# A change to a kernel

A Trainium2 kernel in raw Bass. Each change is traced through the code before it is run; then its result is given, and at the end why.

## The inputs

From the reference program:

~~~python
D_MODEL = 1024
BATCH = 1
SEQ = 256
DEPTH = 1
N_MIXERS = 4
EPS = 1e-6
CONV_WIDTH = 31
HGRN_EXPAND = 128
HGRN_HEADS = D_MODEL // HGRN_EXPAND
HGRN_CHUNK = 64
POOL_WINDOWS = (2, 4, 8, 16)
POOL_GROUPS = len(POOL_WINDOWS)
POOL_DIM = D_MODEL // POOL_GROUPS
SB_HEADS = 16
SB_HEAD_DIM = D_MODEL // SB_HEADS
SB_BLOCK = 128
MOE_GROUPS = 4
MOE_EXPERTS_PER_GROUP = 8
MOE_EXPERTS = MOE_GROUPS * MOE_EXPERTS_PER_GROUP
MOE_TOP_K = 2
MOE_HIDDEN = D_MODEL // 2
MOE_BLOCK = 128
DEPTH_2 = 2
N_A = DEPTH_2 // 2
N_B = DEPTH_2 - N_A
H_A = 16
NOPE_A = 64
ROPE_A = 32
V_A = 64
Q_LORA = 768
KV_LORA = 256
WIDTH_A = H_A * V_A
QBLOCK = 128
H_B = 16
HD_B = 64
WIDTH_B = H_B * HD_B
MOBA_BLOCK = 256
MOBA_TOPK = 3
QCHUNK = 8
THETA = 10000.0
LN_EPS = 1e-5
RMS_EPS = 1e-6
ALPHA = (2 * DEPTH_2) ** 0.25
BETA = (8 * DEPTH_2) ** (-0.25)
_drawn_inputs = setup_inputs
def setup_inputs(seed=0):
    out = dict(first_inputs(seed))
    for name, value in second_inputs(seed + 1).items():
        if name != "x":
            out[name + "_2"] = value
    return out
def setup_inputs(seed=0):
    import zlib
    import numpy as np
    out = dict(_drawn_inputs(seed))
    spreads = {}
    factors = {'ada_b': 3.007,
     'norm_mix_g': 5.403,
     'conv_b_in': 8.0,
     'conv_b_dw': 7.356,
     'conv_ln_g': 4.909,
     'conv_ln_b': 6.692,
     'moe_b_rg': 8.0,
     'moe_b_re': 8.0,
     'mla_q_norm_2': 8.0,
     'mla_kv_norm_2': 8.0}
    for name, (base, spread) in spreads.items():
        noise = np.random.default_rng([zlib.crc32(name.encode()), seed]).standard_normal(out[name].shape)
        drawn = base * np.exp(spread * noise) if base else spread * noise
        out[name] = __import__('jax').numpy.asarray(drawn.astype(out[name].dtype))
    for name, factor in factors.items():
        out[name] = (out[name] * factor).astype(out[name].dtype)
    return out
~~~

## The kernel

This version passes the check below. Parts that the changes do not touch are left out, as marked.

~~~python
from contextlib import ExitStack
import numpy as np
import concourse.bass as bass
from concourse import mybir
ALU = mybir.AluOpType
ACT = mybir.ActivationFunctionType
F32 = mybir.dt.float32
I32 = mybir.dt.int32
AX = mybir.AxisListType
P = 128
T = 256
NT = T // P
D = 1024
KD = D // P
TAPS = 31
EXPERTS = 32
GROUPS = 4
PER_GROUP = EXPERTS // GROUPS
CHOICES = GROUPS + EXPERTS
HIDDEN = 512
KF = HIDDEN // P
SLOTS_A = 2 * T
WIN = 64
# ... lines 24 to 29 left out
HEADS = 16
NOPE, ROPE = 64, 32
QK = NOPE + ROPE
HD = 64
KQ = 768 // P
KKV = 256 // P
SCALE_A = QK ** -0.5
# ... lines 37 to 42 left out
PEELED = EXPERTS - LOOPS * BODY
# ... lines 44 to 46 left out
SUMS = 3
LAST = KD - 1
PE_ORDER = (0, 1, 2, 3, 4, LAST, 5, 6)
DIAGS = 8
# ... lines 51 to 57 stand in the diff
R_STRICT, R_IOTA = 0, P
R_IOTA32 = R_IOTA
R_IOTA2 = P + SLOTS_A
R_COLS = 2 * P + SLOTS_A
A_MASK, A_COS, A_SIN = 0, T, 2 * T
A_COLS = 3 * T
# ... lines 64 to 73 left out
def two_blocks(nc, A, out):
    with ExitStack() as ctx:
        def sb(name, shape, dt=F32):
            return ctx.enter_context(nc.sbuf_tensor(name, shape, dt))
        sems = {}
        def sem(name):
            if name not in sems:
                sems[name] = ctx.enter_context(nc.semaphore(name))
            return sems[name]
        R0 = RING * SLOT
        R = R0 + KD * T
# ... lines 85 to 91 left out
        ps = [ctx.enter_context(nc.psum_tensor(f"bank{i}", [P, 512], F32)) for i in range(8)]
# ... lines 93 to 137 left out
        cq = area(R, KQ + KKV, T)
# ... lines 139 to 144 left out
        raw = area(R + 6144, 4, 2 * T)
        prob = area(R + 8192, 4, 3 * P)
        prob_t = area(R + 9728, 4, 3 * P)
        ac = arena[:, R + 11264:R + 11264 + A_COLS]
# ... lines 149 to 157 left out
        x_rows = area(R, NT, D)
        affine = area((RING_C + 1) * SLOT, 4, D)
        stats = area(R + 12312, NT, 20)
        def slot(s, k=KD, n=512):
            return arena[:, s * SLOT:s * SLOT + k * n].rearrange("p (k n) -> p k n", k=k)
        use, fills, reads = {}, [0] * 8, [0] * 8
        def plan(name, b, readers=1, counted=1):
            use[name] = (b, fills[b], reads[b], reads[b] + readers)
            fills[b] += counted
            reads[b] += readers
# ... lines 168 to 180 left out
        plan("mean1", 4, readers=0)
# ... lines 182 to 184 left out
        for g, banks in enumerate(((2, 3), (4, 7), (0, 0))):
            for t in range(NT):
                plan(("tok", t, g), banks[t], counted=int(t == 1 or g < 2), readers=0)
# ... lines 188 to 194 left out
        for j in range(KD):
            plan(("first", j), 1 + j % 7)
        for half in range(2):
# ... lines 198 to 200 left out
        for n in range(4):
            plan(("acc", n), 4 + n, readers=2, counted=0)
        plan("ms3", 5)
        for j in range(KQ + KKV):
            plan(("cq", j), j % 4)
# ... lines 206 to 208 left out
        for j in range(KD):
            plan(("gate", 0, j), j % 4)
        for t in range(NT):
# ... lines 212 to 220 stand in the diff
                    for j in range(KD):
                        plan(("raw", n, j), (j + 2) % 4, readers=2)
                    for w in range(KD if n else NT):
# ... lines 224 to 226 left out
            if layer == 0:
                for t in range(NT):
                    for half in range(2):
                        plan(("rows", t, half), 6 + half)
            for i in range(HEADS):
# ... lines 232 to 238 left out
            for t in range(NT):
                for half in range(2):
                    if layer == 0:
                        plan(("back", t, half), 4 + 2 * t + half, readers=4)
        def may_fill(pe, name):
            b, _, before, _ = use[name]
            if before:
                pe.wait_ge(sem(f"bank{b}_read"), before)
            return ps[b]
        def filled(eng, name):
            b, n, _, _ = use[name]
            eng.wait_ge(sem(f"bank{b}_full"), n + 1)
            return ps[b]
        def full(name):
            return sem(f"bank{use[name][0]}_full")
        def read(name):
            return sem(f"bank{use[name][0]}_read")
        def moved(eng, name):
            b, _, _, after = use[name]
            eng.wait_ge(sem(f"bank{b}_read"), after)
        def partly_moved(eng, name, n):
            b, _, before, _ = use[name]
# ... lines 261 to 271 left out
        def chunk(name, s, parts, last):
            chunks.append((name, s, parts, last))
        order = [("ada", i) for i in range(4)] + [("glu", i) for i in range(4)] \
            + [("ada", i) for i in range(4, 10)] + [("proj1", 0), ("proj1", 1), ("ada", 10), ("ada", 11)]
        for i, (kind, n) in enumerate(order):
# ... lines 277 to 279 left out
            elif kind == "glu":
# ... lines 281 to 301 left out
        for kind, w in (("kv", A["w_kv"]), ("in", A["w_in_b"])):
            for n in range(4):
                s = next_c()
                if n < 2:
                    last = ("raw", int(kind == "in"), 4 * n + 3)
                else:
                    last = ("v2", 1, n - 2) if kind == "kv" else ("gate", 1, 4 * n - 5)
# ... lines 309 to 321 left out
        def arrived(eng, name):
            eng.wait_ge(sem(f"slot{place[name]}"), landed[name])
            return place[name]
# ... lines 325 to 338 left out
        def _(sp):
            def load(i):
                _, s, parts, _ = chunks[i]
                for dst, src in parts:
                    sp.dma_start(dst, src).then_inc(sem(f"slot{s}"), 16)
# ... lines 344 to 346 left out
            for i in range(CHUNKS_A):
                if i >= RING:
                    filled(sp, chunks[i - RING][3])
                if chunks[i][0] in (("ada", 3), ("glu", 0)):
# ... lines 351 to 355 left out
                    sp.dma_start(arena[:, s * SLOT + half:(s + 1) * SLOT], src[:, half:SLOT]) \
                        .then_inc(sem(f"slot{s}"), 16)
                else:
                    load(i)
            def load_matrix(e, b, m):
                s = 3 * b + m
                src = expert_w[m][bass.ds(e, 1)].rearrange("e p n -> p (e n)")
                sp.dma_start(whole(s), src).then_inc(sem(f"slot{s}"), 16)
# ... lines 364 to 382 left out
            last, b = EXPERTS - 1, PEELED - 1
            sp.wait_ge(gu_full, last - BODY + 1)
            half = SLOT // 2
            for lo in (0, half):
                for m in range(2):
                    s = 3 * b + m
                    src = expert_w[m][last:last + 1].rearrange("e p n -> p (e n)")
                    sp.dma_start(arena[:, s * SLOT + lo:s * SLOT + lo + half], src[:, lo:lo + half]) \
                        .then_inc(sem(f"slot{s}" if lo else f"last_upper{m}"), 16)
            sp.wait_ge(y_full, last - BODY)
# ... lines 393 to 426 left out
        def _(pool):
# ... lines 428 to 468 left out
            def first_window(e):
# ... lines 470 to 472 left out
                for t in range(NT):
                    ins = pool.tensor_scalar(weighted[e][:, t, :], rc[:, R_IOTA2:R_IOTA2 + P], own[:, e, t:t + 1],
                                             own[:, e, NT + t:NT + t + 1], ALU.is_equal, ALU.mult)
                ins.then_inc(win_ready, 1)
# ... lines 477 to 498 left out
            def add_squares(ready, base, first, n):
                for k in range(1, n):
# ... lines 501 to 503 left out
                    pool.tensor_tensor(sq2[:, first, :], sq2[:, first, :], sq2[:, first + k, :], ALU.add) \
# ... lines 505 to 507 left out
            add_squares("squared5", 0, 0, KQ)
            add_squares("squared5", KQ, KQ, KKV)
            pool.wait_ge(sem("krope_ready"), 1)
# ... lines 511 to 520 stand in the diff
                pool.tensor_scalar(prob[:, b, 0:P], prob[:, b, 0:P], srec[:, b, 0:1], 0.0, ALU.mult, ALU.add)
# ... lines 522 to 527 stand in the diff
                    partly_moved(pool, ("raw", n, j), 1)
                    if n == j == 0:
                        pool.wait_ge(sem("moba_in"), 16)
                    pool.tensor_tensor(raw_b[:, j, :], raw_b[:, j, :], ac[:, A_COS:A_COS + T], ALU.mult) \
# ... lines 532 to 536 left out
            for i in range(2):
                for t in range(NT):
                    if i:
                        pool.wait_ge(sem("rows_scaled"), t + 1)
                    pool.tensor_tensor(x_rows[:, t, :], x_rows[:, t, :], affine[:, i, :], ALU.add if i else ALU.mult) \
                        .then_inc(sem("rows_shifted" if i else "rows_scaled"), 1)
            for i in range(HEADS):
                scale_probs(HEADS + i)
            for t in range(NT):
                x = x_rows[:, t, SPLIT:D]
# ... lines 547 to 554 left out
        def _(act):
# ... lines 556 to 566 left out
            def ada_row(i, at, n):
                bank = filled(act, ("ada", i))
                act.activation(rows_of(i)[:, at * P:(at + n) * P], bank[:, 0:n * P], ACT.Copy) \
# ... lines 570 to 586 left out
            def convolved(j):
                act.wait_ge(sem("sums_used"), j + 1)
                bank = ps[use[("conv", j)][0]]
                act.activation(y[:, j, :], bank[:, 0:T], ACT.Copy).then_inc(read(("conv", j)), 1)
            made = [0]
            def products(j, first, last):
                moved(act, ("glu_a", j))
                for i in range(first, min(last, POOL_TAPS[j])):
# ... lines 595 to 616 left out
            act.activation(y[:, LAST, :], bank[:, 0:T], ACT.Copy).then_inc(read("late"), 1)
# ... lines 618 to 630 left out
            def tok_bank(eng, t, g):
                lo, hi = TOK_GROUPS[g]
# ... lines 633 to 643 left out
            for g in range(3):
                lo, hi = TOK_GROUPS[g]
# ... lines 646 to 654 left out
            for j in range(KD):
                name = ("first", j)
# ... lines 657 to 667 left out
            def move_turned(full_sem, n, b, done):
                act.wait_ge(full_sem, n)
                act.activation(turned_e[b], T_BANK[:, :], ACT.Copy).then_inc(done, 1)
# ... lines 671 to 695 left out
            for j in range(KD):
                partly_moved(act, ("acc", j // 2), j % 2 + 1)
                act.activation(x_raw[:, j, :], xT[:, j, :], ACT.Copy, scale=col("final_g", j)).then_inc(sem("x_raw"), 1)
            for j in range(KD):
                act.activation(sq2[:, j, :], xT[:, j, :], ACT.Square).then_inc(sem("squared3"), 1)
            act.dma_start(ac, A["k_mla"]).then_inc(sem("mla_in"), 16)
            act.dma_start(arena[:, R + 12352:R + 12352 + KD * ROPE], A["w_rope"][0]).then_inc(sem("wrope_in"), 16)
            norm_std("ms3", D, eps6)
            for j in range(KQ + KKV):
                moved(act, ("cq", j))
                act.activation(sq2[:, j, :], cq[:, j, :], ACT.Square).then_inc(sem("squared5"), 1)
            def latent_std(i, name):
                act.wait_ge(sem("latent_var"), i + 1)
                act.activation(std2, ps[use[name][0]][:, T:2 * T], ACT.Sqrt).then_inc(read(name), 1)
# ... lines 710 to 713 left out
            act.activation(raw[NOPE:QK, 3, 0:T], bank[NOPE:QK, 0:T], ACT.Copy).then_inc(read("krope"), 1)
# ... lines 715 to 718 left out
            for t in range(NT):
                name = ("v1", t, 0)
                bank = filled(act, name)
                act.activation(v[:, t, 0:512], bank[:, :], ACT.Copy).then_inc(read(name), 1)
            for g in range(HEADS // 4):
                name = ("kn", g)
# ... lines 725 to 742 stand in the diff
                            moved(act, ("s", layer, i))
                            act.activation(prob[:, b, 0:P], prob[:, b, 0:P], ACT.Exp, bias=smin[:, b, 0:1],
                                           scale=-1.0, accum_out=ssum[:, b, 0:1]).then_inc(sem("exp_done"), 1)
# ... lines 746 to 751 stand in the diff
                            bank = filled(act, name)
                            if i >= 4:
                                filled(act, ("o", layer, (i - 4) // 2))
                            act.activation(prob_t[:, i % 4, :], bank[:, 0:3 * P], ACT.Copy).then_inc(read(name), 1)
# ... lines 756 to 769 left out
            act.dma_start(ac[:, A_COS:A_COS + B_COLS], A["k_moba"]).then_inc(sem("moba_in"), 16)
            out_norm(0)
            for n in range(2):
                for j in range(KD):
                    name = ("raw", n, j)
# ... lines 775 to 777 left out
                    act.activation(raw_b[:, j, :], bank[:, 0:T], ACT.Copy).then_inc(read(name), 1)
                for w in range(KD if n else NT):
# ... lines 780 to 783 left out
                    else:
                        act.activation(v[:, w, 0:512], bank[:, :], ACT.Copy).then_inc(read(name), 1)
# ... lines 786 to 788 left out
        def _(pe):
            pe.sem_inc(t_full, C_T)
            pe.wait_ge(sem("consts_in"), 16)
            def total(name, src, tiles, ready):
                bank = may_fill(pe, name)
                for k in range(tiles):
                    ready(k)
                    mm = pe.matmul(bank[:, 0:T], ones, src[:, k, :], start=(k == 0), stop=(k == tiles - 1))
                mm.then_inc(full(name), 1)
            def project(name, w, lo, m, rhs, k0=0, n=T, at=0, part=0, tiles=KD, done=True, ready=None):
                bank = ps[use[name][0]]
                for k in range(tiles):
                    if ready:
                        ready(k)
                    mm = pe.matmul(bank[part:part + m, at:at + n], w[:, k, lo:lo + m], rhs[:, k0 + k, :],
                                   start=(k == 0), stop=(k == tiles - 1))
                if done:
                    mm.then_inc(full(name), 1)
            def ada(first, n):
                pe.wait_ge(sem("c_ready"), 1)
                bank = may_fill(pe, ("ada", first))
                if n == 2:
                    ws = [slot(arrived(pe, ("ada", first + i))) for i in range(n)]
# ... lines 812 to 816 left out
                    mm.then_inc(full(("ada", first)), 1)
# ... lines 818 to 831 left out
                mm.then_inc(full(("ada", first)), 1)
            def ada_columns(first, at, n, to):
# ... lines 834 to 838 left out
                mm.then_inc(full(("mod", first)), 1)
            for b in range(4, 8):
                pe.matmul(ps[b][:, 0:T], ones, consts[:, 0:T], start=True, stop=True).then_inc(sem("primed"), 1)
# ... lines 842 to 893 left out
            def add_to_mean(first, last):
# ... lines 895 to 899 left out
                if last == KD:
                    mm.then_inc(full("mean1"), 1)
# ... lines 902 to 919 left out
            def token_major(g):
                lo, hi = TOK_GROUPS[g]
                for t in range(NT):
# ... lines 923 to 928 left out
                    if g < 2 or t == 1:
                        mm.then_inc(full(("tok", t, g)), 1)
            def logits(first, last):
# ... lines 932 to 936 left out
                if last == KD:
                    mm.then_inc(full("logit_rows"), 1)
# ... lines 939 to 948 left out
            pe.matmul(bank[0:1, 0:CHOICES], ones[0:1, 0:1], brow[0:1, :], start=False, stop=True) \
                .then_inc(full("shift_row"), 1)
# ... lines 951 to 953 left out
            pe.matmul(bank[:, 0:CHOICES], ones[0:1, :], shift_row, start=True, stop=True).then_inc(full("shift_all"), 1)
# ... lines 955 to 965 left out
            mm.then_inc(full("logit"), 1)
# ... lines 967 to 977 left out
            pe.matmul(bank[:, 64:96], ones, picked[:, 1, :], start=False, stop=True).then_inc(full("rank"), 1)
            for j in range(KD):
# ... lines 980 to 987 left out
                mm.then_inc(full(name), 1)
            def gather(half):
                for j in range(KD):
# ... lines 991 to 996 left out
                    mm.then_inc(full(name), 1)
# ... lines 998 to 1006 left out
            def turn(b):
                for t in range(NT):
                    lo = KF * WIN + t * P
# ... lines 1010 to 1029 left out
            def begin(e, b, uses, first=False):
                if not first:
                    pe.wait_ge(win_ready, e + 1)
                def both():
                    pe.wait_ge(sem(f"slot{3 * b}"), uses(3 * b, 0))
                    pe.wait_ge(sem(f"slot{3 * b + 1}"), uses(3 * b + 1, 0))
# ... lines 1036 to 1047 left out
                gate_up(b, slot(3 * b + 1), slot(3 * b), ready).then_inc(gu_full, 1)
            def finish(e, b, uses, second=False, third=False):
                b1, b2 = (b - 1) % BODY, (b - 2) % BODY
                pe.wait_ge(hid_ready, e)
                turn(b1).then_inc(t_full, 1)
                if not second:
                    pe.wait_ge(y_moved, e - 1)
                    combine(b2, first=third)
                pe.wait_ge(sem(f"slot{3 * b1 + 2}"), uses(3 * b1 + 2, -1 if b == 0 else 0))
                pe.wait_ge(t_moved, e)
                down(b1, slot(3 * b1 + 2, KF, D)).then_inc(y_full, 1)
            def last_uses(s, back):
                return (LOOPS + 1 + back) * 16 + EXPERT_BASE[s]
            for e in range(BODY):
                begin(e, e, lambda s, back: EXPERT_BASE[s] + 16, first=e == 0)
# ... lines 1063 to 1079 left out
            with pe.If(more):
                with pe.Fori(0, 3 * EXPERTS) as n:
                    pe.wait_ge(sem("over_window"), n + 1)
                    gate_up(0, slot(1), slot(0)).then_inc(sem("over_gate_up"), 1)
                    pe.wait_ge(sem("over_hidden"), n + 1)
                    turn(0).then_inc(sem("over_turned"), 1)
                    pe.wait_ge(sem("over_turned_moved"), n + 1)
                    down(0, slot(2, KF, D)).then_inc(sem("over_down"), 1)
                    pe.wait_ge(sem("over_down_moved"), n + 1)
                    combine(0).then_inc(sem("over_done"), 1)
            def sum_of(name, at, added):
                bank = may_fill(pe, name)
                pe.wait_ge(sem("squares_added"), added)
                pe.matmul(bank[:, 0:T], ones, sq2[:, at, :], start=True, stop=True).then_inc(full(name), 1)
            for n in range(2):
                w = slot(arrived(pe, ("cq", n)))
                for j in range(4 * n, 4 * n + 4):
                    may_fill(pe, ("cq", j))
                    project(("cq", j), w, (j % 4) * P, P, x_raw,
# ... lines 1099 to 1101 left out
            sum_of("msq", 0, KD - 1 + KQ - 1)
            pe.wait_ge(sem("wrope_in"), 16)
            may_fill(pe, "krope")
            pe.wait_ge(sem("x_normed"), KD)
            project("krope", wrope, 0, ROPE, xT, part=NOPE)
            sum_of("mskv", KQ, KD - 1 + KQ - 1 + KKV - 1)
            for j in range(KD):
                if j % 4 == 0:
                    w = slot(arrived(pe, ("gate", 0, j // 4)))
                may_fill(pe, ("gate", 0, j))
                project(("gate", 0, j), w, (j % 4) * P, P, xT)
            w = slot(arrived(pe, "ukv"), KKV, 2048)
            wv = w.rearrange("p k (h c) -> p k h c", c=P)
            def values_a(t, n):
                name = ("v1", t, n)
                bank = may_fill(pe, name)
                for k in range(KKV):
                    pe.wait_ge(sem("latent_ready"), KQ + k + 1)
                    mm = pe.matmul(bank[:, :].rearrange("p (h c) -> p h c", c=HD), cq[:, KQ + k, t * P:(t + 1) * P],
                                   wv[:, k, 8 * n:8 * n + 8, NOPE:P], start=(k == 0), stop=(k == KKV - 1))
# ... lines 1122 to 1141 stand in the diff
                    for c in range(4):
# ... lines 1143 to 1148 stand in the diff
                    name = ("v2", t, 1)
                    bank = may_fill(pe, name) if k == 0 else ps[use[name][0]]
                    mm = pe.matmul(bank[:, :], xT[:, k, t * P:(t + 1) * P], w[:, k, :],
                                   start=(k == 0), stop=(k == KD - 1), skip_group_check=True)
                    if k == KD - 1:
                        mm.then_inc(full(name), 1)
            def to_rows(t, half):
                name = ("rows", t, half)
                bank = may_fill(pe, name)
                for j in range(4):
                    mm = pe.transpose(bank[:, j * P:(j + 1) * P], xT[:, 4 * half + j, t * P:(t + 1) * P], ident)
                mm.then_inc(full(name), 1)
            def out_part(layer, t, halves, ws, first, last):
                for half in halves:
                    name = ("out", layer, t, half)
                    bank = may_fill(pe, name) if first == 0 else ps[use[name][0]]
                    for k in range(first, last):
# ... lines 1166 to 1169 left out
                    if last == KD:
                        mm.then_inc(full(name), 1)
            def attention(layer, q_of, k_of, ready, fill):
                ws = [slot(place["wo", layer, half]) for half in range(2)]
                for n in range(PAIRS + 2):
                    if n < PAIRS:
                        ready(n)
                        names = [("s", layer, 2 * n + c) for c in range(2)]
                        banks = [may_fill(pe, name) for name in names]
                        for c in range(2):
                            pe.matmul(banks[c][:, 0:P], q_of(2 * n + c)[:, 0:P], k_of(2 * n + c)[:, 0:P],
                                      start=True, stop=True)
# ... lines 1182 to 1188 stand in the diff
                            for half in range(2):
                                arrived(pe, ("wo", layer, half))
                        out_part(layer, 0, range(2), ws, *OUT_PARTS[n])
                    if 1 <= n <= PAIRS:
                        for i in (2 * n - 2, 2 * n - 1):
                            name = ("pt", layer, i)
                            bank = may_fill(pe, name)
                            pe.wait_ge(sem("probs_ready"), HEADS * layer + i + 1)
# ... lines 1197 to 1199 left out
                            mm.then_inc(full(name), 1)
                    if n >= 2:
                        name = ("o", layer, n - 2)
                        bank = may_fill(pe, name)
# ... lines 1204 to 1215 left out
                        mm.then_inc(full(name), 1)
            def out_layer(layer):
                ws = [slot(place["wo", layer, half]) for half in range(2)]
                out_part(layer, 0, range(2), ws, OUT_PARTS[max(OUT_PARTS)][1], KD)
                for half in range(2):
                    out_part(layer, 1, (half,), ws, 0, KD)
                    if layer == 0:
                        if half:
                            w = slot(arrived(pe, ("kv", 0)))
                            for j in range(EARLY):
                                may_fill(pe, ("raw", 0, j))
                                project(("raw", 0, j), w, j * P, P, xT[:, :, 0:P], n=P, done=False,
                                        ready=(lambda k: partly_moved(pe, ("back", 0, k // 4), k % 4 + 1)) if j == 0 else None)
                        turn_back(half)
            def turn_back(t):
                pe.wait_ge(sem("row_normed"), t + 1)
                for half in range(2):
                    name = ("back", t, half)
                    bank = may_fill(pe, name)
                    for j in range(4):
                        mm = pe.transpose(bank[:, j * P:(j + 1) * P],
                                          x_rows[:, t, (4 * half + j) * P:(4 * half + j + 1) * P], ident)
                    mm.then_inc(full(name), 1)
            def ready_a(n):
                if n == 0:
                    pe.wait_ge(sem("krope_spread"), 1)
                    for g in range(HEADS // 4):
                        moved(pe, ("kn", g))
                    pe.wait_ge(sem("mla_in"), 16)
                    for t in range(NT):
                        moved(pe, ("v1", t, 0))
# ... lines 1247 to 1256 stand in the diff
                for t in range(NT):
                    partly_moved(pe, ("back", t, k // 4), k % 4 + 1)
            for n, kind in enumerate(("kv", "in")):
                for j in range(KD):
                    if j % 4 == 0:
                        w = slot(arrived(pe, (kind, j // 4)))
                    early = n == 0 and j < EARLY
                    if not early:
                        may_fill(pe, ("raw", n, j))
                    project(("raw", n, j), w, (j % 4) * P, P, xT[:, :, P:T] if early else xT,
                            n=P if early else T, at=P if early else 0, ready=layer_ready if n == j == 0 else None)
                if n == 0:
                    w = slot(arrived(pe, (kind, 2)))
                    for t in range(NT):
                        name = ("v2", t, 0)
                        bank = may_fill(pe, name)
# ... lines 1273 to 1275 left out
                        mm.then_inc(full(name), 1)
                    arrived(pe, (kind, 3))
                else:
                    for j in range(KD):
                        if j % 4 == 0:
                            w = slot(arrived(pe, (kind, 2 + j // 4)))
                        may_fill(pe, ("gate", 1, j))
# ... lines 1283 to 1288 left out
            attention(1, lambda i: qb[HD * (i % 2):HD * (i % 2) + HD, i // 2, :],
                      lambda i: kb[HD * (i % 2):HD * (i % 2) + HD, i // 2, :], ready_b,
                      lambda n: values_b(slot(place["kv", 3]), sum(VALUE_PARTS[:n]), VALUE_PARTS[n]))
            out_layer(1)
        @block.vector
        def _(dve):
            steps = [0]
            def then(ins):
                steps[0] += 1
                ins.then_inc(sem("vector_step"), 1)
# ... lines 1299 to 1307 left out
            def rstd_of(name):
                return inverse(name, ps[use[name][0]][:, T:2 * T])
# ... lines 1310 to 1349 left out
            def tap(j, i):
                to, w, side = ps[use[("conv", j)][0]][:, 0:T], PE_TAPS[j] + POOL_TAPS[j] + i, j % 2
                done = sem("tap_odd" if side else "tap_even")
                if i == 0:
# ... lines 1354 to 1357 left out
                    ins = dve.tensor_scalar(to, u[:, j, w:w + T], col("conv_w_dw", w * KD + j), col("conv_b_dw", j),
                                            ALU.mult, ALU.add)
                else:
                    dve.wait_ge(done, taps_done[side])
                    ins = dve.scalar_tensor_tensor(out=to, in0=u[:, j, w:w + T], scalar=col("conv_w_dw", w * KD + j),
                                                   in1=to, op0=ALU.mult, op1=ALU.add)
                if w == TAPS - 1:
                    ins.then_inc(sem("chain_odd" if side else "chain_even"), 1)
                else:
                    ins.then_inc(done, 1)
# ... lines 1368 to 1430 left out
            for t in range(NT):
                ins = dve.scalar_tensor_tensor(out=logit[:, t, :], in0=bank[:, t * 64:t * 64 + CHOICES],
                                               scalar=rstd_tok[:, t:t + 1], in1=shift_all, op0=ALU.mult, op1=ALU.add)
                if t == 0:
                    ins.then_inc(sem("first_logit"), 1)
            ins.then_inc(read("logit"), 1)
# ... lines 1437 to 1439 left out
            def first_max(values, n, most, flags, cand, picked):
                then(dve.tensor_reduce(most, values, AX.X, ALU.max))
                then(dve.tensor_tensor(flags, values, wide(most, n), ALU.is_equal))
                for t in range(NT):
                    ins = dve.scalar_tensor_tensor(out=cand[:, t, :], in0=flags[:, t, :], scalar=-64.0,
                                                   in1=iota32[:, 0:n], op0=ALU.mult, op1=ALU.add)
                    if t < NT - 1:
                        ins.then_inc(sem("first_half"), 1)
                        first[0] += 1
                then(ins)
                dve.wait_ge(sem("first_half"), first[0])
                then(dve.tensor_reduce(mn, cand, AX.X, ALU.min))
                then(dve.tensor_tensor(picked, cand, wide(mn, n), ALU.is_equal))
            first = [0]
# ... lines 1454 to 1529 left out
            for r in range(1, 4):
                lo = EXPERTS + 4 + EXPERTS * (r - 1)
# ... lines 1532 to 1570 left out
            def latent(j):
                bank = filled(dve, ("cq", j))
                dve.tensor_copy(cq[:, j, :], bank[:, 0:T]).then_inc(read(("cq", j)), 1)
# ... lines 1574 to 1578 left out
            dve.tensor_scalar(eps_var, ps[use["ms3"][0]][:, 0:T], EPS / D, EPS * EPS, ALU.mult, ALU.add) \
# ... lines 1580 to 1582 left out
            for j in range(2, KQ + KKV):
# ... lines 1584 to 1591 left out
            latent_var("msq", KQ * P)
            latent_var("mskv", KKV * P)
            rq = rstd_of("msq")
            for j in range(KQ):
                moved(dve, ("cq", j))
                dve.scalar_tensor_tensor(out=cq[:, j, :], in0=cq[:, j, :], scalar=col("mla_q_norm_2", j), in1=rq,
                                         op0=ALU.mult, op1=ALU.mult).then_inc(sem("latent_ready"), 1)
            rkv = rstd_of("mskv")
            for j in range(KKV):
                moved(dve, ("cq", KQ + j))
                dve.scalar_tensor_tensor(out=cq[:, KQ + j, :], in0=cq[:, KQ + j, :],
# ... lines 1603 to 1605 left out
            cosA = ac[NOPE:QK, A_COS:A_COS + T]
            sinA = ac[NOPE:QK, A_SIN:A_SIN + T]
            dve.wait_ge(sem("mla_in"), 16)
            moved(dve, "krope")
            k_raw, k_turn = raw[NOPE:QK, 3, 0:T], raw[NOPE:QK, 3, T:2 * T]
            then(dve.stream_shuffle(k_turn, k_raw, swap))
            then(dve.tensor_tensor(k_turn, k_turn, sinA, ALU.mult))
            then(dve.tensor_tensor(k_raw, k_raw, cosA, ALU.mult))
            dve.tensor_tensor(k_raw, k_raw, k_turn, ALU.add).then_inc(sem("krope_ready"), 1)
            for g in range(HEADS // 4):
                name = ("kn", g)
# ... lines 1617 to 1637 stand in the diff
                name = ("s", layer, i)
                bank = filled(dve, name)
                if i >= 4:
                    filled(dve, ("pt", layer, i - 4))
# ... lines 1642 to 1644 left out
                dve.wait_ge(sem("scores_part"), HEADS * layer + i + 1)
# ... lines 1646 to 1648 left out
            def attention(layer, scale):
                for n in range(PAIRS + 3):
                    if n < PAIRS:
                        lowest(layer, 2 * n, scale)
                    if 1 <= n <= PAIRS:
                        b = (2 * n - 2) % 4
                        dve.wait_ge(sem("exp_done"), 2 * (HEADS * layer + 2 * n))
                        dve.reciprocal(srec[:, b:b + 2, :].rearrange("p b t -> p (b t)"),
                                       ssum[:, b:b + 2, :].rearrange("p b t -> p (b t)")) \
                            .then_inc(sem("sum_inverse"), 1)
                    if n < PAIRS:
# ... lines 1660 to 1673 stand in the diff
                name = ("v2" if layer else "v1", t, 1)
                bank = filled(dve, name)
                dve.tensor_copy(v[:, t, 512:D], bank[:, :]).then_inc(read(name), 1)
# ... lines 1677 to 1681 left out
            def out_norm(layer):
                for t in range(NT):
                    for half in range(2):
                        name = ("out", layer, t, half)
                        if layer == 0:
                            moved(dve, ("rows", t, half))
                        elif half == 0:
# ... lines 1689 to 1692 left out
                        x = x_rows[:, t, half * 512:(half + 1) * 512]
# ... lines 1694 to 1700 left out
                    if layer == 0:
                        dve.wait_ge(sem("row_inverse"), t + 1)
                        dve.tensor_scalar(x_rows[:, t, :], x_rows[:, t, :], stats[:, t, 12:13],
                                          stats[:, t, 15:16], ALU.subtract, ALU.mult).then_inc(sem("row_normed"), 1)
                    else:
                        x = x_rows[:, t, 0:SPLIT]
# ... lines 1707 to 1723 left out
            for n in range(2):
                for j in range(KD):
                    name = ("raw", n, j)
                    bank = filled(dve, name)
                    partly_moved(dve, name, 1)
                    for lo in range(0, P, half_hd):
                        to = lo + half_hd if lo % HD == 0 else lo - half_hd
                        ins = dve.tensor_tensor(turned[to:to + half_hd, j, :], bank[lo:lo + half_hd, 0:T],
                                                ac[lo:lo + half_hd, A_SIN:A_SIN + T], ALU.mult)
                        if lo < P - half_hd:
                            steps[0] += 1
                            ins.then_inc(sem("vector_step"), 1)
                    ins.then_inc(read(name), 1)
# ... lines 1737 to 1744 left out
def tiles(w, n):
# ... lines 1746 to 1779 left out
def shape_constants():
# ... lines 1781 to 1795 left out
    mla[:, A_COS:A_COS + T] = np.tile(cos, (P // ROPE, 1))
# ... lines 1797 to 1816 left out
~~~

## The check

Each version is built for the chip and then run in the instruction-level simulator with its race detector on. The run must end, and the outputs must be finite and agree with the reference within bounds. A version can fail by a data race, a semaphore race, a deadlock, NaN or inf, wrong values, a read of memory that it has not written, or a refusal by the build. The simulator fills memory that was never written with NaN and refuses most reads of bytes that still belong to an earlier tile.

## Change 1, to the kernel above

~~~diff
--- before.py
+++ after.py
@@ -51,7 +51,8 @@
 SPLIT = 640
 PAIRS = HEADS // 2
 EARLY = 2
-VALUE_PARTS = (3, 3, 3, 3, 2, 2)
+VALUE_PARTS = (3, 3, 3, 3, 2, 2, 0)
+FILLED = 7
 OUT_PARTS = {6: (0, 1), 7: (1, 2), 8: (2, 4), 9: (4, 6)}
 C_IDENT, C_ONES = 0, P
 TOK_GROUPS = ((0, 4), (4, 7), (7, 8))
@@ -212,9 +213,11 @@
             plan(("v1", t, 0), t)
         for g in range(HEADS // 4):
             plan(("kn", g), g % 4, readers=2)
-        for g in range(HEADS // 4):
+        for g in range(HEADS // 4 - 1):
             plan(("qn", g), g % 2, readers=2)
             plan(("qr", g), 2 + g % 2)
+        plan(("qn", 3), 6, readers=2)
+        plan(("qr", 3), 7)
         for layer in (0, 1):
             if layer:
                 for n in range(2):
@@ -511,10 +514,12 @@
             src = raw[NOPE:QK, 3, 0:T].unsqueeze(1).broadcast_to((ROPE, HEADS, T))
             pool.tensor_copy(kh[NOPE:QK, :, :], src).then_inc(sem("krope_spread"), 1)
             pool.wait_ge(sem("krope_spread"), 1)
-            for g in range(HEADS // 4):
+            def query_cos(g, b):
                 pool.wait_ge(sem("q_shuffled"), g + 1)
-                pool.tensor_tensor(raw[:, g % 2, 0:T], raw[:, g % 2, 0:T], ac[:, A_COS:A_COS + T],
+                pool.tensor_tensor(raw[:, b, 0:T], raw[:, b, 0:T], ac[:, A_COS:A_COS + T],
                                    ALU.mult).then_inc(sem("q_cos"), 1)
+            for g in range(HEADS // 4 - 1):
+                query_cos(g, g % 2)
             def scale_probs(n):
                 pool.wait_ge(sem("sum_inverse"), n // 2 + 1)
                 b = n % 4
@@ -522,6 +527,8 @@
                 pool.tensor_scalar(prob[:, b, P:3 * P], prob[:, b, P:3 * P], srec[:, b, 1:2], 0.0,
                                    ALU.mult, ALU.add).then_inc(sem("probs_ready"), 1)
             for i in range(HEADS):
+                if i == 6:
+                    query_cos(3, 3)
                 scale_probs(i)
             for n in range(2):
                 for j in range(KD):
@@ -725,18 +732,37 @@
                 bank = filled(act, name)
                 act.activation(kh[0:NOPE, 4 * g:4 * g + 4:2, :], bank[0:NOPE, :].rearrange("p (h n) -> p h n", h=2),
                                ACT.Copy).then_inc(read(name), 1)
-            for g in range(HEADS // 4):
+            def query_nope(g):
                 name = ("qn", g)
                 bank = filled(act, name)
                 act.activation(qh[0:NOPE, 4 * g:4 * g + 4:2, :], bank[0:NOPE, :].rearrange("p (h n) -> p h n", h=2),
                                ACT.Copy).then_inc(read(name), 1)
+            def query_rope(g, b):
                 name = ("qr", g)
                 bank = filled(act, name)
-                if g >= 2:
-                    act.wait_ge(sem("q_ready"), g - 1)
-                act.activation(raw[:, g % 2, 0:T], bank[:, 0:T], ACT.Copy).then_inc(read(name), 1)
+                act.activation(raw[:, b, 0:T], bank[:, 0:T], ACT.Copy).then_inc(read(name), 1)
+            for g in range(HEADS // 4 - 1):
+                query_nope(g)
+                if g == 2:
+                    act.wait_ge(sem("q_ready"), 1)
+                query_rope(g, g % 2)
+            def rows_moved(t, half):
+                name = ("rows", t, half)
+                bank = filled(act, name)
+                act.activation(x_rows[:, t, half * 512:(half + 1) * 512], bank[:, :], ACT.Copy).then_inc(read(name), 1)
             def attention(layer):
                 for n in range(PAIRS + 1):
+                    if layer == 0:
+                        if n == 2:
+                            query_nope(3)
+                        if n == 3:
+                            act.wait_ge(sem("krope_spread"), 1)
+                            query_rope(3, 3)
+                        if n == 5:
+                            rows_moved(0, 0)
+                        if n == 6:
+                            rows_moved(0, 1)
+                            rows_moved(1, 0)
                     if n < PAIRS:
                         for i in (2 * n, 2 * n + 1):
                             b = i % 4
@@ -746,6 +772,8 @@
                             act.activation(prob[:, b, P:3 * P], prob[:, b, P:3 * P], ACT.Exp,
                                            bias=smin[:, b, 1:2], scale=-1.0, accum_out=ssum[:, b, 1:2]) \
                                 .then_inc(sem("exp_done"), 1)
+                    if layer == 0 and n == 6:
+                        rows_moved(1, 1)
                     if n:
                         for i in (2 * n - 2, 2 * n - 1):
                             name = ("pt", layer, i)
@@ -1122,20 +1150,21 @@
                 mm.then_inc(full(name), 1)
             for t in range(NT):
                 values_a(t, 0)
-            def pairs(name, w, heads, lo, rhs, k0, tiles):
-                bank = may_fill(pe, name)
-                for c in range(2):
+            def pairs(name, w, heads, lo, rhs, k0, tiles, columns=(0, 1)):
+                bank = may_fill(pe, name) if columns[0] == 0 else ps[use[name][0]]
+                for c in columns:
                     for k in range(tiles):
                         for half in range(2):
                             mm = pe.matmul(bank[half * NOPE:(half + 1) * NOPE, c * T:(c + 1) * T],
                                            w[:, k, heads + 2 * c + half, lo:lo + NOPE], rhs[:, k0 + k, :],
                                            start=(k == 0), stop=(k == tiles - 1), skip_group_check=True)
-                mm.then_inc(full(name), 1)
+                if columns[-1] == 1:
+                    mm.then_inc(full(name), 1)
             for g in range(HEADS // 4):
                 pairs(("kn", g), wv, 4 * g, 0, cq, KQ, KKV)
-            for g in range(HEADS // 4):
-                w = slot(arrived(pe, ("uq", g)), KQ, 384).rearrange("p k (h c) -> p k h c", c=QK)
-                pairs(("qn", g), w, 0, 0, cq, 0, KQ)
+            def query_slot(g):
+                return slot(arrived(pe, ("uq", g)), KQ, 384).rearrange("p k (h c) -> p k h c", c=QK)
+            def query_rope(g, w):
                 name = ("qr", g)
                 bank = may_fill(pe, name)
                 for k in range(KQ):
@@ -1143,6 +1172,10 @@
                         mm = pe.matmul(bank[ROPE * c:ROPE * (c + 1), 0:T], w[:, k, c, NOPE:QK], cq[:, k, :],
                                        start=(k == 0), stop=(k == KQ - 1), skip_group_check=True)
                 mm.then_inc(full(name), 1)
+            for g in range(HEADS // 4 - 1):
+                w = query_slot(g)
+                pairs(("qn", g), w, 0, 0, cq, 0, KQ)
+                query_rope(g, w)
             def values_b(w, lo, n):
                 for i in range(lo, lo + n):
                     t, k = divmod(i, KD)
@@ -1182,7 +1215,7 @@
                         for c in range(2):
                             pe.matmul(banks[c][:, P:3 * P], q_of(2 * n + c)[:, P:T], k_of(2 * n + c)[:, 0:T],
                                       start=True, stop=True).then_inc(full(names[c]), 1)
-                    if n < 6:
+                    if n < FILLED:
                         fill(n)
                     if n in OUT_PARTS:
                         if n == min(OUT_PARTS):
@@ -1247,10 +1280,19 @@
                 moved(pe, ("qn", n // 2))
                 pe.wait_ge(sem("q_ready"), n // 2 + 1)
             def fill_a(n):
-                if n < NT:
-                    values_a(n, 1)
-                else:
-                    to_rows(*divmod(n - NT, 2))
+                if n < 2:
+                    pairs(("qn", 3), query_slot(3), 0, 0, cq, 0, KQ, (n,))
+                elif n == 2:
+                    query_rope(3, query_slot(3))
+                elif n < 5:
+                    values_a(n - 3, 1)
+                if n == 4:
+                    to_rows(0, 0)
+                elif n == 5:
+                    to_rows(0, 1)
+                    to_rows(1, 0)
+                elif n == 6:
+                    to_rows(1, 1)
             attention(0, lambda i: qh[0:QK, i, :], lambda i: kh[0:QK, i, :], ready_a, fill_a)
             out_layer(0)
             def layer_ready(k):
@@ -1617,21 +1659,29 @@
                 bank = filled(dve, name)
                 dve.tensor_copy(kh[0:NOPE, 4 * g + 1:4 * g + 4:2, :],
                                 bank[NOPE:2 * NOPE, :].rearrange("p (h n) -> p h n", h=2)).then_inc(read(name), 1)
-            for g in range(HEADS // 4):
+            def query_nope(g):
                 name = ("qn", g)
                 bank = filled(dve, name)
                 dve.tensor_copy(qh[0:NOPE, 4 * g + 1:4 * g + 4:2, :],
                                 bank[NOPE:2 * NOPE, :].rearrange("p (h n) -> p h n", h=2)).then_inc(read(name), 1)
+            def query_turn(g, b):
                 moved(dve, ("qr", g))
-                q, turn = raw[:, g % 2, 0:T], raw[:, g % 2, T:2 * T]
+                q, turn = raw[:, b, 0:T], raw[:, b, T:2 * T]
                 dve.stream_shuffle(turn, q, swap).then_inc(sem("q_shuffled"), 1)
                 dve.wait_ge(sem("q_shuffled"), g + 1)
                 then(dve.tensor_tensor(turn, turn, ac[:, A_SIN:A_SIN + T], ALU.mult))
+            def query_add(g, b, first, last):
+                q, turn = raw[:, b, 0:T], raw[:, b, T:2 * T]
                 dve.wait_ge(sem("q_cos"), g + 1)
-                for c in range(4):
+                for c in range(first, last):
                     part = slice(ROPE * c, ROPE * (c + 1))
                     ins = dve.tensor_tensor(qh[NOPE:QK, 4 * g + c, :], q[part], turn[part], ALU.add)
-                ins.then_inc(sem("q_ready"), 1)
+                if last == 4:
+                    ins.then_inc(sem("q_ready"), 1)
+            for g in range(HEADS // 4 - 1):
+                query_nope(g)
+                query_turn(g, g % 2)
+                query_add(g, g % 2, 0, 4)
             mask = ac[:, A_MASK:A_MASK + T]
             def lowest(layer, i, scale):
                 b = i % 4
@@ -1660,14 +1710,15 @@
                         lowest(layer, 2 * n + 1, scale)
                     if n >= 3:
                         merge(layer, n - 3)
-                    if layer == 0 and n < NT:
-                        values(layer, n)
-                    elif layer == 0 and n < 6:
-                        t, half = divmod(n - NT, 2)
-                        name = ("rows", t, half)
-                        bank = filled(dve, name)
-                        dve.tensor_copy(x_rows[:, t, half * 512:(half + 1) * 512], bank[:, :]) \
-                            .then_inc(read(name), 1)
+                    if layer == 0:
+                        if n == 2:
+                            query_nope(3)
+                        elif n == 3:
+                            query_turn(3, 3)
+                        if n in (3, 4):
+                            values(layer, n - 3)
+                        if n in (4, 5):
+                            query_add(3, 3, 2 * (n - 4), 2 * (n - 4) + 2)
                     elif layer and n in (2, 5):
                         values(layer, n // 3)
             def values(layer, t):
~~~

### Trace

1. Hunks in order.
   - Constants: `VALUE_PARTS` gains a 0, and `FILLED = 7`.
   - Plan: ("qn",3) moves to bank 6 with 2 readers, ("qr",3) to bank 7.
   - Pool: cos for group 3 uses `raw[:, 3]`, issued before `scale_probs(6)`.
   - ACT: group 3 and the four `rows` copies move inside attention 0, at n = 2, 3, 5, 6.
   - PE: `pairs` can be split by column. `fill_a` now does qn3 (n=0,1), qr3 (2), v1(0,1) (3), v1(1,1)+rows(0,0) (4), rows(0,1)+rows(1,0) (5), rows(1,1) (6).
   - DVE: group 3 is handled at n=2..5, values at n=3,4, and it has no rows copies.

2. Does the plan order match fill order in banks 6 and 7? `plan(("rows", t, half), 6 + half)` gives 6,7,6,7. The plan of v1(t,1) is not printed; alternating banks 6+t would give bank 6: qn3, v1(0,1), rows(0,0), rows(1,0), and bank 7: qr3, v1(1,1), rows(0,1), rows(1,1). Both match PE issue order. The new plans stand before the layer loop, and qn3 and qr3 fill first. No s, pt or o fill can lie in these banks between, because rows(0,0) was already filled at n=2 and rows(1,1) at n=5 among them.

3. Could the split `pairs` lose bits or be read half done? At n=0, columns=(0,) takes `may_fill` and column 0 runs its whole k group. At n=1, `ps[use[name][0]]` is taken and column 1 starts. The Trainium skill's PSUM page says a start clears bits, not data, and column 0 needs no further accumulation. Only the second call increments full, so both readers see a finished bank. Closed.

4. Trips n=0..3, seeking a cycle. ACT n=2 and DVE end of n=2 read qn3, full since PE n=1. DVE there has run lowest(4), lowest(5), needing pt(0), pt(1) from PE n=1. PE n=2 fills qr3 before its pt(2), pt(3). ACT n=3 waits krope_spread 1, then copies qr3. PE n=3 fills v1(0,1) after both qn3 reads. DVE n=3 runs lowest(6), lowest(7) (pt(3), PE n=2), then `query_turn(3, 3)`, then values(0), full from PE n=3. No wait points forward.

5. Trip n=4. Pool `query_cos(3,3)` waits q_shuffled 4, given at DVE n=3. Before it, scale_probs(5) needs sum_inverse 3, the reciprocal of DVE n=3, which precedes query_turn. scale_probs(6) needs sum_inverse 4 (DVE n=4), while query_add at the end of DVE n=4 needs only q_cos 4. That cos lies ahead of scale_probs(6) in the Pool queue. PE n=4: v1(1,1) waits for ACT's qr3 copy, rows(0,0) for DVE's v1(0,1) copy; both happen at n=3. No cycle.

6. Trips n=5 and 6. PE n=5: rows(0,1) waits for DVE values(1) at n=4; rows(1,0) waits for ACT `rows_moved(0,0)` at the top of n=5. ACT reaches that after pt(6), pt(7) from PE n=4. PE n=6: `ready_a` waits q_ready 4; increments are three from groups 0..2 and one from query_add with last==4 at DVE n=5. That needs s(10), s(11) from PE n=5 and pt(7). PE then issues s(12), s(13), then rows(1,1), which needs `rows_moved(0,1)` at the top of ACT n=6. The out fill follows; if in bank 7 it waits for `rows_moved(1,1)` after exps 12 and 13. Those need DVE lowest(12), lowest(13), which need pt(8), pt(9) of PE n=5. Closed without a cycle.

7. Does `raw[:, 3]` collide with krope? `raw` has 4 tiles of 512 columns, R+6144 to R+8192, so tile 3 ends where `prob` begins. K's values lie in `raw[NOPE:QK, 3, ...]`, read by Pool's spread. ACT waits krope_spread 1 before overwriting 0:T. DVE's turn write at T:2T follows moved("qr",3), hence ACT's wait, hence krope_ready. ACT writes all 128 partitions, the shuffle writes all of turn, so no unwritten byte is read. Dropping the old q_ready 2 wait is harmless, since tile 1 is not reused by group 3.

8. Does the rows copy overwrite live cq? `x_rows = area(R, NT, D)` and `cq = area(R, KQ + KKV, T)` both span R to R+2048. qn3 and qr3 read cq 0..5, and the delayed values_a reads cq 6,7 at n=3,4. rows(0,0) is transposed after values_a(1,1) in the same `fill_a(4)`, and ACT's first copy waits for its full. The Trainium skill's TensorE page states matmuls complete in program order, so the full covers all cq reads. The tightest spot is closed by fill order inside n=4.

9. The rows writer is now ACT and the first reader DVE. `moved(dve, ("rows", t, half))` in out_norm waits for the bank_read that ACT increments. Later Pool and PE readers follow row_normed or later chains. ACT may read PSUM and write SBUF. Covered.

10. Is v's upper half ready for `o`? Heads 8+ are used from PE n=6; DVE copies v1(1,1) at n=4. The wait sits in left-out lines. The same attention body for layer 1 sees v2(1,1) copied only at DVE n=5, and the guess from this, not a proof, is that a shared wait must stand at n≥6. A layer-specific earlier wait is unseen.

11. Weights: uq3 is now held until PE n=2 and ukv until n=4, while wo(0,*) is first wanted at n=6. SP waits on named fills, so a later release delays loads without a visible cycle. The chunk table lines are left out. The tables in ac are rewritten by ACT's k_moba DMA after attention(0). The sin read is waited by `then`, the cos read by q_cos 4 on DVE, and ACT then follows DVE through s(13..15).

12. qh for heads 12..15: ACT and DVE write the nope part, PE at n=6 waits moved("qn",3) and q_ready 4. The split adds place c=0,1 at n=4 and c=2,3 at n=5 on one strict FIFO queue, with the increment last. Layer 1: parts sum to 16, and n=6 gives `values_b(w, 16, 0)`, an empty range that creates no instruction.

13. Weighing: no race, cycle or unwritten read follows from the printed lines. The riskiest new access is ACT's write of x_rows over cq after the delayed values_a, closed by the full of rows(0,0) issued behind it. Residual doubt lies in the hidden v1 wait and chunk table. The forecast is a pass.

Verdict before the run: it passes the check (chance of passing: 85 in 100).

### Result

The version passed the check.

## Why change 1 passed

A near version deadlocked:

~~~text
DeadlockException: Deadlock detected!
simulate(): machine quiescent with 17 timeline(s) still parked — deadlock:
  Core 0: PE waits for ACT, ACT waits for PE.
  The program has branches, so an instruction said to be still to come may never run.
  Core 0: PE is stuck at I-4855 (Matmult, kernel.py:1201): bank7_read (Sem147) is 13 and must be >= 14. ACT I-1593 (Activation, kernel.py:752) would add 1, but comes 4 ins
~~~

From that version to this one:

~~~diff
--- before.py
+++ after.py
@@ -764,6 +764,4 @@
                             rows_moved(0, 1)
                             rows_moved(1, 0)
-                        if n == 7:
-                            rows_moved(1, 1)
                     if n < PAIRS:
                         for i in (2 * n, 2 * n + 1):
@@ -775,4 +773,6 @@
                                            bias=smin[:, b, 1:2], scale=-1.0, accum_out=ssum[:, b, 1:2]) \
                                 .then_inc(sem("exp_done"), 1)
+                    if layer == 0 and n == 6:
+                        rows_moved(1, 1)
                     if n:
                         for i in (2 * n - 2, 2 * n - 1):
~~~

The tightest place is iteration 6 of attention 0. PE runs `to_rows(1, 1)` into bank 7, then `out_part(layer, 0, range(2), ws, *OUT_PARTS[n])`, and only afterwards pt(10) and pt(11). ACT now owns the read that frees bank 7.

In the near version that read stood at the top of ACT's n == 7, behind the copies of pt(10) and pt(11). The message fits this. PE needs bank7_read to reach 14 and has 13. Counting through the diff's line numbers puts the named ACT instruction on the activation in `rows_moved`, and the PE matmul likely on `out_part`, whose matmul lines are left out. PE waits for ACT's read, and ACT waits for a pt fill that PE has not issued.

Here `if layer == 0 and n == 6: rows_moved(1, 1)` stands after the exponentials of heads 12 and 13 and before `if n:`. Those exponentials need s(12) and s(13), issued before the fill, and scores that need pt(8) and pt(9) from PE's n = 5. The read therefore happens without pt(10).

The rule comes from the code and the message: on a queue in program order, a bank's read must not stand behind work that its waiting writer issues later.

On a chip. No chip run of this version is shown, and a pass in the simulator leaves that open.

The trace in hindsight. The forecast was right. Step 6 decided it: the out fill "if in bank 7" waits for `rows_moved(1,1)` after exps 12 and 13, which need only pt(8) and pt(9). The near run settles that doubt: a PE matmul does wait on bank7_read at this point. Step 13 ranked the `x_rows` write over `cq` as riskiest, while the near run shows the out fill was the tight place. Step 2 assumed v1(t,1) alternates banks 6 and 7. Step 10's "a shared wait must stand at n≥6" was a guess from layer 1, and step 11 rested on the unseen chunk table. The pass settles these for the simulator: no wrong fill order, missing wait or load cycle showed.

To carry over. When the read that frees a PSUM bank moves to another engine's queue, find the bank's next fill and list what the writer issues only after it. The read must come before any wait on that later work.
